# A change to a kernel

A Trainium2 kernel in Tile. Each change is traced through the code before it is run; then its result is given, and at the end why.

## The inputs

From the reference program:

~~~python
D_MODEL = 1024
BATCH = 1
SEQ = 256
DEPTH = 2
GRID_W = 64
CTX_LEN = 256
N_MIXERS = 2
N_A_LAYERS = (DEPTH + 1) // 2
N_B_LAYERS = DEPTH // 2
N_DENSE_LAYERS = (DEPTH + 1) // 2
N_MOE_LAYERS = DEPTH // 2
EPS = 1e-6
NEG_BIG = -1e30
HG_HEADS = 8
HG_DK = 128
HG_DV = D_MODEL // HG_HEADS
HG_FDIM = HG_HEADS * HG_DK
HG_IN_DIM = 3 * HG_FDIM + 2 * D_MODEL
HG_CHUNK = 32
SW_HEADS = 16
SW_KV_HEADS = 4
SW_GROUP = SW_HEADS // SW_KV_HEADS
SW_HEAD_DIM = 64
SW_Q_DIM = SW_HEADS * SW_HEAD_DIM
SW_KV_DIM = SW_KV_HEADS * SW_HEAD_DIM
SW_WINDOW = 128
SW_BLOCK = 128
ROPE_THETA = 10000.0
D_FF = 2816
N_EXPERTS = 8
TOP_K = 2
D_EXPERT = 3584
kernel_name = 'hybrid_hgrn2_swa_moe_diffusion_trunk'
_drawn_inputs = setup_inputs
def setup_inputs(seed: int = 0) -> dict:
    key = jax.random.key(seed)
    ks = jax.random.split(key, 20)
    d = D_MODEL
    nrm = lambda k, shape, s: jax.random.normal(k, shape, jnp.float32) * s
    return {
        'x': nrm(ks[0], (BATCH, SEQ, d), 1.0),
        'c': nrm(ks[1], (BATCH, d), 1.0),
        'ctx': nrm(ks[2], (BATCH, CTX_LEN, d), 1.0),
        'c_ctx': nrm(ks[3], (d,), 1.0),
        'w_mod': nrm(ks[4], (DEPTH, d, 6 * d), 0.5 * d ** -0.5),
        'b_mod': nrm(ks[5], (DEPTH, 6 * d), 0.01),
        'hg_w_in': nrm(ks[6], (N_A_LAYERS, d, HG_IN_DIM), d ** -0.5),
        'hg_lb_logits': nrm(ks[7], (N_A_LAYERS, 2, HG_FDIM), 1.0),
        'hg_norm_w': 1.0 + nrm(ks[8], (N_A_LAYERS, HG_DV), 0.1),
        'hg_w_out': nrm(ks[9], (N_A_LAYERS, d, d), d ** -0.5),
        'sw_w_qkv': nrm(ks[10], (N_B_LAYERS, d, SW_Q_DIM + 2 * SW_KV_DIM), d ** -0.5),
        'sw_q_norm': 1.0 + nrm(ks[11], (N_B_LAYERS, SW_HEAD_DIM), 0.1),
        'sw_k_norm': 1.0 + nrm(ks[12], (N_B_LAYERS, SW_HEAD_DIM), 0.1),
        'sw_sink': nrm(ks[13], (N_B_LAYERS, SW_HEADS), 1.0),
        'sw_w_out': nrm(ks[14], (N_B_LAYERS, SW_Q_DIM, d), SW_Q_DIM ** -0.5),
        'ff_w_gate_up': nrm(ks[15], (N_DENSE_LAYERS, d, 2 * D_FF), d ** -0.5),
        'ff_w_down': nrm(ks[16], (N_DENSE_LAYERS, D_FF, d), D_FF ** -0.5),
        'moe_router': nrm(ks[17], (N_MOE_LAYERS, d, N_EXPERTS), d ** -0.5),
        'moe_w_gate_up': nrm(ks[18], (N_MOE_LAYERS, N_EXPERTS, d, 2 * D_EXPERT), d ** -0.5),
        'moe_w_down': nrm(ks[19], (N_MOE_LAYERS, N_EXPERTS, D_EXPERT, d), D_EXPERT ** -0.5),
    }
def setup_inputs(seed=0):
    import zlib
    import numpy as np
    out = dict(_drawn_inputs(seed))
    spreads = {}
    factors = {'sw_q_norm': 8.0, 'sw_k_norm': 8.0, 'sw_sink': 8.0}
    for name, (base, spread) in spreads.items():
        noise = np.random.default_rng([zlib.crc32(name.encode()), seed]).standard_normal(out[name].shape)
        drawn = base * np.exp(spread * noise) if base else spread * noise
        out[name] = jnp.asarray(drawn.astype(out[name].dtype))
    for name, factor in factors.items():
        out[name] = (out[name] * factor).astype(out[name].dtype)
    return out
~~~

## The kernel

This version passes the check below. Parts that the changes do not touch are left out, as marked.

~~~python
from contextlib import ExitStack, nullcontext
import numpy as np
import concourse.bass as bass
import concourse.tile as tile
from concourse import mybir
F32 = mybir.dt.float32
F32R = mybir.dt.float32r
I32 = mybir.dt.int32
U32 = mybir.dt.uint32
AF = mybir.ActivationFunctionType
ALU = mybir.AluOpType
AX = mybir.AxisListType
PSUM = bass.MemoryType.PSUM
P = 128
D = 1024
KB = D // P
NT = 512
NCTX = 256
EPS = 1e-6
HEADS = 8
LEVELS = (1, 2, 4, 8, 16, 32, 64)
FB = 22
SW_H = 16
NE = 8
DE = 3584
EB = DE // P
EC = DE // 512
BIG = 3.0e38
HALF = (slice(0, NCTX), slice(NCTX, NT))
PE_MOD1 = (10, 11)
DVE_MOD1 = tuple(c for c in range(24) if c // 2 not in PE_MOD1)
def view(ap, off, dims):
    return bass.AP(tensor=ap.tensor, offset=ap.offset + off, ap=[list(ap.ap[0])] + [list(d) for d in dims])
class Trunk:
    def __init__(self, tc, ctx, ins, out):
        self.tc, self.nc, self.ins, self.out, self.ctx = tc, tc.nc, ins, out, ctx
        self.const = ctx.enter_context(tc.tile_pool(name="const", bufs=1))
        self.stream = ctx.enter_context(tc.tile_pool(name="stream", bufs=2))
        self.psum = ctx.enter_context(ExitStack())
        self.resident = ctx.enter_context(ExitStack())
        self.hp, self.xp = (self.pool(ctx, n, "right") for n in ("hp", "xp"))
        self.work = self.pool(self.resident, "work", "right")
        self.slots = {"raw": [(self.stream, 4)], "whi": [(self.stream, 2)], "wlo": [(self.stream, 2)]}
        self.turn = {"raw": 0, "whi": 0, "wlo": 0}
    def pool(self, es, name, side=None):
        return es.enter_context(self.tc.tile_pool(name=name, bufs=1, side=side, reuse_waits="tile"))
    def banks(self, **tags):
        self.psum.close()
        self.ps = self.psum.enter_context(self.tc.tile_pool(name="ps", bufs=1, space=PSUM, reuse_waits="tile"))
        self.tags = tags
    def bank(self, tag):
        return self.ps.tile([P, NT], F32, name="ps_" + tag, tag=tag, bufs=self.tags[tag])
    def more(self, pool, **bufs):
        for tag, n in bufs.items():
            self.slots[tag].append((pool, n))
            self.turn[tag] = 0
    def slot(self, tag, dtype):
        at = self.turn[tag]
        self.turn[tag] = (at + 1) % sum(n for _, n in self.slots[tag])
        for pool, n in self.slots[tag]:
            if at < n:
                if pool is None:
                    return self.x[:, 0].rearrange("p k n -> p (k n)")
                return pool.tile([P, 2048], dtype, name=tag, tag=tag, bufs=n)
            at -= n
    def fewer(self):
        for tag in self.slots:
            self.slots[tag] = self.slots[tag][:1]
            self.turn[tag] = 0
    def raw(self, src, n, pieces=(0,)):
        t = self.slot("raw", F32)
        m = n // len(pieces)
        for i in pieces:
            self.nc.sync.dma_start(t[:, i * m:(i + 1) * m], src[:, i * m:(i + 1) * m])
        return t[:, :n]
    def split_into(self, hi, lo, x, pieces=(0,)):
        m = x.shape[1] // len(pieces)
        for i in pieces:
            at = slice(i * m, (i + 1) * m)
            self.nc.scalar.activation(hi[:, at], x[:, at], AF.Copy)
            self.nc.vector.tensor_tensor(lo[:, at], x[:, at], hi[:, at].bitcast(F32), op=ALU.subtract)
    def weights(self, src, n, pool=None, pieces=(0,), loads=(0,)):
        r = self.raw(src, n, loads)
        if pool:
            hi, lo = (pool.tile([P, 2048], F32R, name=t, tag=t, bufs=2) for t in ("ohi", "olo"))
        else:
            hi, lo = self.slot("whi", F32R), self.slot("wlo", F32R)
        self.split_into(hi[:, :n], lo[:, :n], r, pieces)
        return hi[:, :n], lo[:, :n]
    def mm3(self, out, l, r, first, last):
        mm = self.nc.tensor.matmul
        mm(out, l[0], r[0], start=first, stop=False)
        mm(out, l[0], r[1], start=False, stop=False)
        mm(out, l[1], r[0], start=False, stop=last)
    def keep_warm(self, t, x, n):
        for _ in range(n):
            self.nc.tensor.matmul(t[:, :x.shape[1]], self.ones, x, start=True, stop=True)
    def setup(self):
        nc = self.nc
        c = self.const
        self.ident = c.tile([P, P], F32, name="ident")
        nc.sync.dma_start(self.ident, self.ins["ident"])
        ct = c.tile([P, KB, 2], F32, name="ct")
        nc.sync.dma_start(ct, self.ins["cT"])
        self.x = self.xp.tile([P, 2, KB, 256], F32, name="x")
        for d in range(0, KB, 2):
            nc.sync.dma_start(self.x[:, :, d:d + 2], self.ins["xT"][:, :, d:d + 2])
        self.bmod = c.tile([P, 2, 48], F32, name="bmod")
# ... lines 109 to 111 left out
        self.ones = c.tile([P, P], F32, name="ones")
        nc.vector.memset(self.ones, 1.0)
        self.cs = c.tile([P, KB, 32], F32, name="cs")
        nc.vector.memset(self.cs, 0.0)
        sg = c.tile([P, KB, 2], F32, name="sg")
        nc.scalar.activation(sg, ct, AF.Sigmoid)
        nc.vector.tensor_tensor(self.cs[:, :, 0:2], ct, sg, op=ALU.mult)
        self.warm = c.tile([P, 2], F32, name="warm")
        nc.vector.memset(self.warm, EPS)
        self.sqacc, self.rstd = [None, None], [None, None]
        self.h = [self.hp.tile([P, KB, NT], F32R, name=n) for n in ("hhi", "hlo")]
        self.mod = [c.tile([P, 48, 2], F32, name=f"mod{i}") for i in range(2)]
    def modulation(self, layer, cc, tag="a"):
        nc = self.nc
        part = self.bank(tag)
        for kh in range(2):
            w = self.raw(self.ins["wmod0"][cc - 1, kh] if layer == 0 else self.ins["wmod1"][PE_MOD1.index(cc), kh], 2048).rearrange("p (k n) -> p k n", k=4)
            for j in range(4):
                nc.tensor.matmul(part[32 * j:32 * j + 32, :], self.cs[:, kh * 4 + j, :], w[:, j, :],
                                 start=(kh == 0), stop=(kh == 1), tile_position=(0, 32 * j))
        psb = self.work.tile([P, NT], F32, name="psb", tag="psb", bufs=2)
        nc.scalar.copy(psb, part)
        def finish():
            tr = self.bank(tag)
            for f in range(4):
                nc.tensor.transpose(tr[:, f * P:(f + 1) * P], psb[:, f * P:(f + 1) * P], self.ident)
            m = self.mod[layer][:, cc * 4:cc * 4 + 4, :]
            nc.vector.tensor_reduce(m, tr.rearrange("p (f j m) -> p f m j", f=4, j=4)[:, :, 0:2, :], axis=AX.X, op=ALU.add)
            self.modbias(layer, cc * 4, 4)
        return finish
    def modulation_block(self, d, tag):
# ... lines 143 to 147 left out
        psb = self.work.tile([P, NT], F32, name="psb", tag="psb", bufs=2)[:, :256]
        nc.scalar.copy(psb, part)
        def finish():
            tr = self.bank(tag)[:, :256]
            for f in range(2):
                nc.tensor.transpose(tr[:, f * P:(f + 1) * P], psb[:, f * P:(f + 1) * P], self.ident)
            m = self.mod[0][:, 2 * d:2 * d + 2]
            nc.vector.tensor_reduce(m, tr.rearrange("p (f j m) -> p f m j", f=2, j=4)[:, :, 0:2, :], axis=AX.X, op=ALU.add)
            self.modbias(0, 2 * d, 2)
        return finish
    def modbias(self, layer, f, n):
        m = self.mod[layer][:, f:f + n, :]
        b = self.bmod[:, layer, f:f + n].unsqueeze(2).to_broadcast([P, n, 2])
        self.nc.vector.tensor_tensor(m, m, b, op=ALU.add)
    def modulation1(self, n):
        nc = self.nc
        c = DVE_MOD1[n]
        w = self.raw(self.ins["wmod1t"][n], 2048).rearrange("p (b k) -> p b k", b=2)
        for b in range(2):
            for who in range(2):
                nc.vector.scalar_tensor_tensor(self.junk, w[:, b], 1.0, self.crow[:, who], op0=ALU.mult, op1=ALU.mult,
                                               accum_out=self.mod[1][:, 2 * c + b, who:who + 1])
        self.modbias(1, 2 * c, 2)
    def mcol(self, layer, part, d, who):
        f = 2 * d + part if layer == 0 and part < 2 else part * 8 + d
        return self.mod[layer][:, f, who:who + 1]
    def squares(self, d, s, first=0, last=KB - 1):
        nc = self.nc
        sq = self.norm_tile()
        if d == last:
            self.preload(self.sqacc[s][:, 0:1])
        nc.scalar.activation(sq, self.x[:, s, d], AF.Square)
        if d == first:
            self.sqacc[s] = sq
        else:
            nc.vector.tensor_tensor(self.sqacc[s], self.sqacc[s], sq, op=ALU.add)
    def preload(self, x):
        self.nc.scalar.activation(self.warm[:, 1:2], x, AF.Abs_reciprocal_sqrt)
    def normalizer(self, s):
        ssq = self.bank("c")[:, :256]
        self.nc.tensor.matmul(ssq, self.ones, self.sqacc[s], start=True, stop=True)
        self.rstd[s], ms, tmp = (self.norm_tile() for _ in range(3))
        self.rsqrt(self.rstd[s], ssq, 1.0 / D, ms, tmp)
    def norm_tile(self):
        return self.work.tile([P, 256], F32, name="norm", tag="norm", bufs=6)
    def rsqrt(self, out, x, scale, ms, tmp):
        nc = self.nc
        nc.scalar.activation(out, x, AF.Abs_reciprocal_sqrt, scale=scale, bias=self.warm[:, 0:1])
        nc.vector.tensor_scalar(ms, x, scale, EPS, op0=ALU.mult, op1=ALU.add)
        nc.vector.tensor_tensor(tmp, out, out, op=ALU.mult)
        nc.vector.scalar_tensor_tensor(tmp, tmp, -0.5, ms, op0=ALU.mult, op1=ALU.mult)
        nc.vector.scalar_tensor_tensor(out, tmp, 1.5, out, op0=ALU.add, op1=ALU.mult)
    def modulated(self, layer, part, s, blocks=range(KB)):
        nc = self.nc
        hi, lo = self.h
        for d in blocks:
            u = self.norm_tile()
            scale, shift = self.mcol(layer, part + 1, d, 1 - s), self.mcol(layer, part, d, 1 - s)
            nc.vector.scalar_tensor_tensor(u, self.x[:, s, d], scale, self.rstd[s], op0=ALU.mult, op1=ALU.mult)
            nc.scalar.activation(hi[:, d, HALF[s]], u, AF.Identity, bias=shift)
            nc.vector.scalar_tensor_tensor(lo[:, d, HALF[s]], u, shift, hi[:, d, HALF[s]].bitcast(F32), op0=ALU.add, op1=ALU.subtract)
    def residual(self, layer, part, d, y, s):
        x = self.x[:, s, d]
        self.nc.vector.scalar_tensor_tensor(x, y, self.mcol(layer, part, d, 1 - s), x, op0=ALU.mult, op1=ALU.add)
    def hgrn2(self):
        nc, ins = self.nc, self.ins
        with ExitStack() as es:
# ... lines 215 to 217 left out
            masks = vp.tile([P, 5, 32], mybir.dt.uint8, name="masks")
            normw = vp.tile([P, P], F32, name="normw")
            V, G = [None] * 4, [None] * 4
            def tok_major(src, c):
                acc = [self.bank("a") for _ in range(2)]
                w = [t.rearrange("p (k n) -> p k n", k=KB) for t in self.weights(src[c], 2048)]
                for i in range(4):
                    for k in range(KB):
                        self.mm3(acc[i // 2][:, i % 2 * 256:i % 2 * 256 + 256], [t[:, k, i * P:(i + 1) * P] for t in h],
                                 [t[:, k, :] for t in w], k == 0, k == KB - 1)
                return acc
            def begin():
                with ExitStack() as es_st:
# ... lines 231 to 233 left out
                    rstd, tmp = (st.tile([P, NT], F32, name=n) for n in ("rstd", "tmp"))
                    square = lambda: st.tile([P, NT], F32, name="sq", tag="sq", bufs=5)
# ... lines 236 to 246 left out
                    xn = st.tile([P, KB, NT], F32, name="xn")
                    for s in range(2):
# ... lines 249 to 254 left out
                        nc.vector.tensor_tensor(xn[:, 0, at], self.x[:, s, 0], r, op=ALU.mult)
                    both = lambda t: t.rearrange("p (s n) -> p s n", s=2)
                    va = [self.bank(t) for t in "aabb"]
                    acc = [self.bank("a") for _ in range(3)]
                    cols = lambda d: (slice(d % 2 * 640, d % 2 * 640 + 256), slice(d % 2 * 640 + 256, d % 2 * 640 + 640))
                    def ready(d):
                        nonlocal r, w
# ... lines 262 to 273 left out
                        for at in (wv, wh):
                            nc.scalar.activation(w[0][:, at], r[:, at], AF.Copy)
                            made = (nc.vector if d else nc.gpsimd).tensor_tensor(w[1][:, at], r[:, at], w[0][:, at].bitcast(F32), op=ALU.subtract)
                        if d == 0:
                            nc.vector.tensor_tensor(both(xn[:, 1]), self.x[:, :, 1], both(rstd), op=ALU.mult)
# ... lines 279 to 287 left out
                    for d in range(KB):
                        now = [[t[:, at] for t in w] for at in cols(d)]
                        more = d == 0 or d % 2 == 1 and d < KB - 1
                        if more:
                            finish = self.modulation_block(1, "c") if d == 0 else self.modulation(0, (d + 1) // 2, "c")
                        for i in range(4):
                            self.mm3(va[i][:, :256], [t[:, d, i * P:(i + 1) * P] for t in h], now[0], d == 0, d == KB - 1)
# ... lines 295 to 300 left out
                    V[0] = vp.tile([P, 4, 256], F32, name="V", tag="V", bufs=2)
# ... lines 302 to 307 left out
            def values(c):
                V[c] = vp.tile([P, 4, 256], F32, name="V", tag="V", bufs=2)
                for i, a in enumerate(tok_major(ins["wv"], c)):
                    nc.scalar.copy(V[c][:, 2 * i:2 * i + 2].rearrange("p a b -> p (a b)"), a)
            def out_gate(c):
                G[c] = hw.tile([P, 4, 256], F32, name="G", tag="G", bufs=4)
                for i, a in enumerate(tok_major(ins["wg"], c)):
                    sg = hw.tile([P, NT], F32, name="gsg", tag="sig", bufs=4)
                    nc.scalar.activation(sg, a, AF.Sigmoid)
                    nc.vector.tensor_tensor(sg, a, sg, op=ALU.mult)
                    nc.gpsimd.tensor_tensor(G[c][:, 2 * i:2 * i + 2].rearrange("p a (h v) -> p (a h) v", h=2),
                                            sg.rearrange("p (h v) -> p h v", h=4),
                                            normw.unsqueeze(1).to_broadcast([P, 4, P]), op=ALU.mult)
            def project(hd):
                acc = [self.bank("a") for _ in range(3)]
                for kh in range(2):
                    w = [t.rearrange("p (k n) -> p k n", k=4) for t in self.weights(ins["whead"][hd, kh], 1536)]
                    for k in range(4):
                        kk = kh * 4 + k
                        for j in range(3):
                            self.mm3(acc[j], [t[:, k, j * P:(j + 1) * P] for t in w], [t[:, kk, :] for t in h], kk == 0, kk == KB - 1)
                return acc
            def gates(hd, acc):
                q = hw.tile([P, NT], F32, name="q", tag="q", bufs=2)
                F = hw.tile([P, 2, NT], F32, name="F", tag="F", bufs=1)
                K = hw.tile([P, 2, NT], F32, name="K", tag="K", bufs=2)
                Q = hw.tile([P, 2, NT], F32, name="Q", tag="Q", bufs=2)
                sg = hw.tile([P, NT], F32, name="qsg", tag="sig", bufs=4)
                nc.scalar.activation(sg, acc[0], AF.Sigmoid)
                nc.vector.tensor_tensor(q, acc[0], sg, op=ALU.mult)
                for dr in range(2):
                    z = acc[1 + dr]
                    nc.scalar.activation(F[:, 1 - dr], z, AF.Sigmoid)
                    kg = hw.tile([P, NT], F32, name="ksg", tag="sig", bufs=4)
# ... lines 342 to 347 left out
                kk = hw.tile([P, NT], F32, name="kk", tag="sig", bufs=4)
                nc.gpsimd.tensor_tensor(kk, K[:, 0], K[:, 1], op=ALU.add)
                return q, kk, F, K, Q
            def levels(hd, q, kk, T, K, Q):
                S = hw.tile([P, 4, P], F32, name="S", tag="S", bufs=2)
                near = hw.tile([P, 4, 32], F32, name="near", tag="near", bufs=2)
                def blocks(keys, queries, m):
                    sp = self.bank("b")
                    for i in range(4):
                        for j in range(P // m):
                            nc.tensor.matmul(sp[m * j:m * j + m, i * m:(i + 1) * m], keys[:, i * P + m * j:i * P + m * j + m], queries(i, j),
                                             start=True, stop=True, tile_position=(0, m * j))
                    return sp[:, :4 * m].rearrange("p (i t) -> p i t", i=4)
                nc.scalar.copy(near, blocks(kk, lambda i, j: q[:, i * P + 32 * j:i * P + 32 * j + 32], 32))
                A, O = K[:, 0], K[:, 1]
                for li, b in enumerate(LEVELS):
                    L, nb = NT // b, 256 // b
                    if b < 32:
                        sp = blocks(A, lambda i, j: view(Q, i * P + 32 * j, [[2 * b, 16 // b], [NT + b, 2], [1, b]]), 32)
                    else:
                        sp = blocks(A, lambda i, j: Q[:, 1 - j % 2, i * P + b * (j ^ 1):i * P + b * (j ^ 1) + b], b)
                        for j in range(P // b):
                            nc.scalar.copy(S[b * j:b * j + b, :, b * (j ^ 1):b * (j ^ 1) + b], sp[b * j:b * j + b])
                    T2 = hw.tile([P, 2, L // 2], F32, name=f"T{2 * b}", tag=f"T{2 * b}", bufs=1)
                    with self.tc.issue_after(self.gated):
                        nc.vector.tensor_tensor(T2, view(T, 0, [[L, 2], [2, nb]]), view(T, 1, [[L, 2], [2, nb]]), op=ALU.mult)
                    A2 = hw.tile([P, NT], F32, name="A", tag="A", bufs=2)
                    if b < 64:
# ... lines 376 to 379 left out
                        for off, t in ((0, L + 1), (3 * b, 2)):
                            sd = [[4 * b, h], [1, b]]
                            nc.vector.tensor_tensor(view(A2, off, sd), view(A, off, sd), view(T, t, [[4, h], [0, b]]), op=ALU.mult)
                    else:
                        dd = [[P, 4], [1, 64]]
                        nc.gpsimd.tensor_copy(view(A2, 64, dd), view(O, 64, dd))
# ... lines 386 to 394 left out
                    A, T = A2, T2
                return S, T, (A, O)
            def states(hd, K, T):
                cols = slice(hd % 2 * P, hd % 2 * P + P)
                st = hw.tile([P, 2, 3, P], F32, name="st", tag="st", bufs=2)
                before = [{}, {}]
                for dr, order in ((0, (0, 1, 2, 3)), (1, (1, 0, 3, 2))):
# ... lines 402 to 405 left out
                    kt = hw.tile([P, 3 * P], F32, name="kt", tag="kt", bufs=1)
# ... lines 407 to 410 left out
                    for j in range(3):
                        i = order[j]
                        if j == 0:
                            nc.vector.tensor_copy(st[:, dr, 0], kv[:, :P])
                        else:
                            nc.vector.scalar_tensor_tensor(st[:, dr, j], st[:, dr, j - 1], T[:, 1 - dr, i:i + 1],
                                                           kv[:, j * P:(j + 1) * P], op0=ALU.mult, op1=ALU.add)
                        before[dr][order[j + 1]] = st[:, dr, j]
                return before
            def readout(hd, S, Q, before):
# ... lines 421 to 423 left out
                for i in range(4):
# ... lines 425 to 429 left out
                    for n, (l, r) in enumerate(terms):
                        nc.tensor.matmul(o[:, tok], l, r, start=(n == 0), stop=(n == len(terms) - 1))
                ss = hw.tile([P, 4, 4], F32, name="ss", tag="ss", bufs=2)
                sq = hw.tile([P, NT], F32, name="osq", tag="sig", bufs=4)
# ... lines 434 to 437 left out
                for i in range(4):
                    tok = slice(i * P, (i + 1) * P)
                    nc.vector.scalar_tensor_tensor(g[:, i, cols], o[:, tok], ss[:, 1, i:i + 1], g[:, i, cols], op0=ALU.mult, op1=ALU.mult)
            def turn(hd):
                tp = self.bank("b")
                for i in range(4):
                    nc.tensor.transpose(tp[:, i * P:(i + 1) * P], G[hd // 2][:, i, hd % 2 * P:hd % 2 * P + P], self.ident)
                self.split_into(h[0][:, hd], h[1][:, hd], tp)
            done, late = [], []
            acc = begin()
            lg = vp.tile([P, 2, HEADS], F32, name="lg")
            nc.sync.dma_start(lg, ins["lb"])
            ex = vp.tile([P, 2, HEADS], F32, name="lex")
            lb = vp.tile([P, 2, HEADS], F32, name="lbd")
            om = vp.tile([P, 2, HEADS], F32, name="lom")
# ... lines 453 to 461 left out
            for hd in range(HEADS):
                S, T, K = levels(hd, *g)
                Q = g[4]
# ... lines 465 to 470 left out
                if hd in (1, 3, 6):
                    values(hd // 2 + 1 if hd < 6 else 3)
                if hd == HEADS - 1:
                    for i in range(HEADS - 2):
                        turn(i)
                    done += [self.modulation(0, c) for c in (8, 9)]
                before = states(hd, K, T)
# ... lines 478 to 485 left out
            for i in (HEADS - 2, HEADS - 1):
                turn(i)
    def outproj(self, src, layer, halves, ahead, at, done):
        with ExitStack() as es:
            ow = self.pool(es, "ow") if len(halves) > 1 else None
            w, y = {}, {}
            def take(d, s, ks):
                if d // 2 not in w:
                    w[d // 2] = [t.rearrange("p (k n) -> p k n", k=KB) for t in self.weights(src[d // 2], 2048, ow if d > 3 else None, range(4))]
                if ks[0] == 0:
                    y[d, s] = self.bank("a")[:, :256]
                for k in ks:
                    self.mm3(y[d, s], [t[:, k, d % 2 * P:d % 2 * P + P] for t in w[d // 2]], [t[:, k, at[s]] for t in self.h], k == 0, k == KB - 1)
                if ks[-1] == KB - 1:
                    self.residual(layer, 2, d, y[d, s], s)
                    done(d, s)
            for d, s in ahead:
                take(d, s, range(KB - 2))
            for s in halves:
                for d in range(KB):
                    take(d, s, range(KB - 2, KB) if (d, s) in ahead else range(KB))
                yield s
    def dense(self):
        nc, ins = self.nc, self.ins
        with ExitStack() as es:
# ... lines 511 to 521 left out
            self.crow = fw.tile([P, 2, D], F32, name="crow")
            self.junk = fw.tile([P, D], F32, name="junk")
# ... lines 524 to 527 left out
            def products(gu, w, cols):
                for j in range(2):
                    for k in range(KB):
                        self.mm3(gu[j][:, cols], [t[:, k, j * P:(j + 1) * P] for t in w], [t[:, k, cols] for t in h], k == 0, k == KB - 1)
            def act(gu):
                sg = fw.tile([P, NT], F32, name="sg", tag="sg", bufs=2)
                nc.scalar.activation(sg, gu[0], AF.Silu)
                nc.vector.tensor_tensor(sg, gu[1], sg, op=ALU.mult)
                hi, lo = (fw.tile([P, NT], F32R, name=n, tag=n, bufs=12) for n in ("ahi", "alo"))
                self.split_into(hi, lo, sg)
                return hi, lo
            def chunk(f):
                return [t.rearrange("p (k n) -> p k n", k=KB) for t in self.weights(ins["ffgu"][f], 2048)]
            def down(g, acts):
                for c in range(4):
                    w = [t.rearrange("p (k n) -> p k n", k=KB) for t in self.weights(ins["ffd"][g, c], 2048)]
                    for j in range(2):
                        d = 2 * c + j
                        y = self.bank("a")
                        for k in range(KB):
                            self.mm3(y, [t[:, k, j * P:(j + 1) * P] for t in w], acts[k], k == 0, k == KB - 1)
                        for s in range(2):
                            self.residual(0, 5, d, y[:, HALF[s]], s)
            def last_down(acts):
                nb = len(acts)
                w = {}
                def take(c, s, first, last):
                    for j in range(2):
                        d = 2 * c + j
                        y = self.bank("a")[:, :256]
                        for k in range(nb):
                            self.mm3(y, [t[:, j * P:(j + 1) * P] for t in w[c][k]], [t[:, HALF[s]] for t in acts[k]], k == 0, k == nb - 1)
                        self.residual(0, 5, d, y, s)
                        self.squares(d, s, first, last)
                for c in (2, 3, 0, 1):
                    if c < 2:
                        r = self.raw(ins["ffd"][2, c][:, :nb * 256], nb * 256)
                        w[c] = []
                        for q in range(nb // 2):
                            hi, lo = (fw.tile([P, NT], F32R, name=n, tag=n, bufs=12) for n in ("ahi", "alo"))
                            self.split_into(hi, lo, r[:, q * NT:(q + 1) * NT])
                            w[c] += [(hi[:, :256], lo[:, :256]), (hi[:, 256:], lo[:, 256:])]
                    else:
                        t = self.weights(ins["ffd"][2, c][:, :nb * 256], nb * 256)
                        w[c] = [[u[:, k * 256:(k + 1) * 256] for u in t] for k in range(nb)]
# ... lines 573 to 584 left out
            for f in range(2, FB):
                gu = [self.bank("a") for _ in range(2)]
                products(gu, chunk(f), slice(0, NT))
                acts.append(act(gu))
                if f < 2 + len(DVE_MOD1):
                    self.modulation1(f - 2)
                if f in (7, 15):
# ... lines 592 to 601 left out
    def keys(self, s):
        for b in range(2):
            for k in range(KB):
                self.mm3(self.ka[b][:, HALF[s]], [t[:, k, b * P:(b + 1) * P] for t in self.kv[0]], [t[:, k, HALF[s]] for t in self.h], k == 0, k == KB - 1)
    def values(self, s):
        va = self.bank("a")
        for i in range(2):
            for k in range(KB):
                self.mm3(va[:, i * 256:(i + 1) * 256], [t[:, k, (2 * s + i) * P:(2 * s + i + 1) * P] for t in self.h],
                         [t[:, k, :] for t in self.kv[1]], k == 0, k == KB - 1)
        return va
    def attention(self):
        nc, ins = self.nc, self.ins
        with ExitStack() as es:
            h = self.h
            self.more(self.pool(self.ctx, "early"), raw=5)
            aw = self.pool(es, "aw")
            cst = aw.tile([P, 4, 256], F32, name="cst")
            nc.sync.dma_start(cst, ins["attc"])
# ... lines 621 to 623 left out
            vec = aw.tile([P, 20], F32, name="vec")
            nc.sync.dma_start(vec, ins["attv"])
            qnw, knw, sink = vec[:, 0:1], vec[:, 1:2], vec[:, 4:20]
            nsink = aw.tile([P, 16], F32, name="nsink")
            nc.vector.tensor_scalar(nsink, sink, -1.0, None, op0=ALU.mult)
            def normed(ps, out, w, first):
# ... lines 630 to 632 left out
                nc.scalar.activation(sq, ps, AF.Square)
                turned, rest = raw[:, first * 256:], 2 - first
                rot = self.bank("c")[:, :rest * 256]
                nc.tensor.matmul(rot, perm, turned, start=True, stop=True)
                ss = self.bank("c")
                nc.tensor.matmul(ss, bd, sq, start=True, stop=True)
                cos3, sin3 = (c.unsqueeze(1).to_broadcast([P, rest, 256]) for c in (cos, sin))
                raw3, rot3 = (c.rearrange("p (r n) -> p r n", n=256) for c in (turned, rot))
                nc.gpsimd.tensor_tensor(raw3, raw3, cos3, op=ALU.mult)
                nc.vector.tensor_tensor(out[:, first:], rot3, sin3, op=ALU.mult)
                nc.gpsimd.tensor_tensor(raw3, raw3, out[:, first:], op=ALU.add)
                self.rsqrt(rs, ss, 1.0 / 64, ms, sq)
                nc.vector.tensor_tensor(out, *(c.rearrange("p (r n) -> p r n", n=256) for c in (raw, rs)), op=ALU.mult)
            nat = (slice(0, 64), slice(64, P))
            K = aw.tile([P, 2, 2, NT], F32R, name="K")
            Klo = aw.tile([P, 2, NT], F32R, name="Klo")
            V = aw.tile([P, 4, 256], F32, name="V")
            Q = {}
            short = lambda: aw.tile([P, 2, 256], F32, name="qk", tag="qk", bufs=2)
            self.keys(1)
            for b in range(2):
                k = short()
                normed(self.ka[b], k, knw, 1)
                k = k.rearrange("p a b -> p (a b)")
                for half in range(2):
                    for rows in nat:
                        nc.scalar.activation(K[rows, b, half], k[nat[half]], AF.Copy)
                    nc.vector.tensor_tensor(Klo[nat[half], b], k[nat[half]], K[nat[half], b, half].bitcast(F32), op=ALU.subtract)
            self.va.append(self.values(1))
            for s in range(2):
                nc.scalar.copy(V[:, 2 * s:2 * s + 2].rearrange("p a b -> p (a b)"), self.va[s])
            def queries(c):
                w = [t.rearrange("p (k n) -> p k n", k=KB) for t in self.weights(ins["swq"][c], 2048)]
                acc = self.bank("a")
                for b in range(2):
                    for k in range(KB):
                        self.mm3(acc[:, b * 256:(b + 1) * 256], [t[:, k, b * P:(b + 1) * P] for t in w], [t[:, k, HALF[1]] for t in h], k == 0, k == KB - 1)
                q = short()
                normed(acc, q, qnw, 0)
                Q[c] = aw.tile([P, 2, 2, 256], F32R, name="Q", tag="Q", bufs=2)
                for half in range(2):
                    hi = Q[c][nat[half], :, half]
                    nc.scalar.activation(hi, q[nat[half]], AF.Copy)
                    nc.vector.tensor_tensor(Q[c][nat[1 - half], :, half], q[nat[half]], hi.bitcast(F32), op=ALU.subtract)
            turns = iter(range(1000))
            place = lambda: self.x[:, 0].rearrange("p k n -> p (k n)")[:, next(turns) % 4 * NT:][:, :NT]
            def scores(j, i):
                out = []
                st = aw.tile([P, 5, 2], F32, name="st", tag="st", bufs=4)
                mx, nm, sm, es, rd = (st[:, q] for q in range(5))
                for half in range(2):
                    s = self.bank("a")
                    q = Q[j // 2][:, j % 2, half, i * P:(i + 1) * P]
                    nc.tensor.matmul(s, q, K[:, j // 4, half], start=True, stop=False)
                    nc.tensor.matmul(s, q[nat[half]], Klo[nat[half], j // 4], start=False, stop=True)
                    part = slice(NT - P, NT) if i == 0 else slice(NCTX, NCTX + P)
                    nc.vector.tensor_tensor(s[:, part], s[:, part], cap[i], op=ALU.min)
                    nc.vector.reduce_max(mx[:, half:half + 1], s, axis=AX.X)
                    out.append(s)
                nc.vector.scalar_tensor_tensor(nm, mx, -0.125, nsink[:, 2 * j:2 * j + 2], op0=ALU.mult, op1=ALU.min)
                for half, s in enumerate(out):
                    out[half] = place()
                    nc.scalar.activation(out[half], s, AF.Exp, bias=nm[:, half:half + 1], scale=0.125, accum_out=sm[:, half:half + 1])
                nc.vector.tensor_tensor(es, sink[:, 2 * j:2 * j + 2], nm, op=ALU.add)
                nc.scalar.activation(es, es, AF.Exp)
                nc.vector.tensor_tensor(rd, sm, es, op=ALU.add)
                nc.vector.reciprocal(rd, rd)
                for half, p in enumerate(out):
                    nc.vector.tensor_scalar(p, p, rd[:, half:half + 1], None, op0=ALU.mult)
                return out
            def turned(ps):
                out = []
                for half, p in enumerate(ps):
                    tp = self.bank("b")
                    for t in range(4):
                        nc.tensor.transpose(tp[:, t * P:(t + 1) * P], p[:, t * P:(t + 1) * P], self.ident)
                    pt = aw.tile([P, NT], F32, name="pt", tag="pt", bufs=4)
                    nc.scalar.copy(pt, tp)
                    out.append(pt)
                return out
            ob = [None]
            def mix(j, i, pts):
                if i == 0:
                    ob[0] = self.bank("c")
                for t in range(4):
                    for half in range(2):
                        kv = 2 * (j // 4) + half
                        nc.tensor.matmul(ob[0][64 * half:64 * half + 64, i * P:(i + 1) * P], V[:, t, kv * 64:(kv + 1) * 64],
                                         pts[half][:, t * P:(t + 1) * P], start=(t == 0), stop=(t == 3), tile_position=(0, 64 * half))
                if i == 1:
                    self.split_into(h[0][:, j, HALF[0]], h[1][:, j, HALF[0]], ob[0][:, :256])
            units = [(j, i) for j in range(KB) for i in range(2)]
            soft, turn = {}, {}
            queries(0)
            for n in range(len(units) + 2):
                if n % 4 == 0 and n < 12:
                    queries(n // 4 + 1)
                if n in (2, 6):
                    self.modulation(1, PE_MOD1[n // 4], "b")()
                if n < len(units):
                    soft[n] = scores(*units[n])
                if 0 < n <= len(units):
                    turn[n - 1] = turned(soft.pop(n - 1))
                if n > 1:
                    mix(*units[n - 2], turn.pop(n - 2))
    def row(self, part, tag):
        nc = self.nc
        dg = [self.work.tile([P, NT], F32, name="dg", tag="psb", bufs=2) for _ in range(2)]
        for c in range(2):
            col = self.mod[1][:, part * 8 + 4 * c:part * 8 + 4 * c + 4, 0:1]
            nc.vector.tensor_tensor(dg[c].rearrange("p (k n) -> p k n", k=4), self.ident.unsqueeze(1).to_broadcast([P, 4, P]),
                                    col.to_broadcast([P, 4, P]), op=ALU.mult)
        def finish(out):
            ps = [self.bank(tag) for _ in range(2)]
            for c in range(2):
                nc.tensor.matmul(ps[c], self.ones, dg[c], start=True, stop=True)
            def take():
                for c in range(2):
                    nc.scalar.copy(out[:, c * NT:(c + 1) * NT], ps[c])
            return take
        return finish
    def experts(self):
        nc, tc, ins = self.nc, self.tc, self.ins
        with ExitStack() as es:
            rp = self.pool(self.resident, "rp", "right")
            cst = rp.tile([P, 2, P], F32, name="moec")
            nc.sync.dma_start(cst, ins["moec"][:, :2])
            tri = cst[:, 0]
            lower = rp.tile([P, NE, NE], mybir.dt.uint8, name="lower")
            nc.vector.tensor_copy(lower, cst[:, 1, :64].rearrange("p (a b) -> p a b", a=8))
            rt = rp.tile([P, KB, NE], F32, name="rt")
            nc.sync.dma_start(rt, ins["router"])
            ew = self.pool(es, "ew")
            iota = ew.tile([P, P], F32, name="iota")
# ... lines 767 to 770 left out
            acc = ew.tile([P, 2, D], F32, name="acc")
            rs = rp.tile([P, 2, KB, NE], F32, name="rs")
            for n, part in enumerate((4, 3)):
                nc.vector.tensor_tensor(rs[:, n], rt, self.mod[1][:, part * 8:part * 8 + 8, 0:1].to_broadcast([P, KB, NE]), op=ALU.mult)
            sr = rp.tile([P, NE], F32, name="sr")
# ... lines 776 to 778 left out
            base = rp.tile([P, NE], F32, name="base")
            nc.vector.tensor_copy(base, ps[:, :NE])
            lg = [self.bank("c"), self.bank("c")]
            ssq = rp.tile([P, 2, 4], F32, name="ssq")
# ... lines 783 to 804 left out
            rstd = ew.tile([P, 2], F32, name="rstd")
            small = rp.tile([P, 3, 2], F32, name="small")
            nc.vector.tensor_reduce(small[:, 0], ssq, axis=AX.X, op=ALU.add)
            self.rsqrt(rstd, small[:, 0], 1.0 / D, small[:, 1], small[:, 2])
            part = lambda t, c, i: t[:, i, 4 * c:4 * c + 4]
            ax = lambda c, i: acc[:, i, c * NT:(c + 1) * NT].rearrange("p (d n) -> p d n", d=4)
            def high(c, i):
                nc.scalar.activation(part(th, c, i), ax(c, i), AF.Copy, scale=rstd[:, i:i + 1])
            def low(c, i):
                nc.vector.scalar_tensor_tensor(part(tl, c, i), ax(c, i), rstd[:, i:i + 1], part(th, c, i).bitcast(F32), op0=ALU.mult, op1=ALU.subtract)
            for i in range(2):
                high(0, i)
            u = self.work.tile([P, NT], F32, name="yn", tag="psb", bufs=2).rearrange("p (d n) -> p d n", d=4)
# ... lines 818 to 820 left out
            logit = ew.tile([P, 2, NE], F32, name="logit")
# ... lines 822 to 825 left out
            cmp = rp.tile(sh, F32, name="cmp")
            ge = rp.tile(sh, F32, name="ge")
            rank = ew.tile([P, 2, NE], F32, name="rank")
# ... lines 829 to 832 left out
            sel = ew.tile([P, 3, 2, NE], F32, name="sel")
# ... lines 834 to 840 left out
            slot = ew.tile([P, 2, 2, NE], F32, name="slot")
# ... lines 842 to 844 left out
            def weigh():
                for r in range(2):
                    nc.vector.tensor_scalar(sel[:, r], rank, float(r), None, op0=ALU.is_equal)
                top = ew.tile([P, 4, 2], F32, name="top")
                pick = ew.tile([P, 2, NE], F32, name="pick")
# ... lines 850 to 852 left out
                mx = ew.tile([P, 2], F32, name="mx")
# ... lines 854 to 865 left out
                most = ew.tile([P, 2 * NE + 1], F32, name="most")
# ... lines 867 to 869 left out
                nc.vector.tensor_copy(mosti, most[:, 2 * NE:])
            turns = iter(range(1000))
            def spare():
                at = D + next(turns) % 2 * NT
                return rest[:, at:at + NT]
            self.resident.close()
            ex = self.pool(es, "ex")
            def onehot(e, over):
                hot = ew.tile([P, 2, P], F32R, name="hot", tag="hot", bufs=1)
                for i in range(2):
                    made = nc.vector.tensor_scalar(hot[:, i], iota, slot[:, over, i, e:e + 1], None, op0=ALU.is_equal)
                return hot, made.ins
            def gather(hot, e):
                xe = [t[:, :, e % 2 * P:e % 2 * P + P] for t in self.h]
                for c in range(4):
# ... lines 885 to 889 left out
                    if c % 2 == 0:
                        room = spare().rearrange("p (c k n) -> p c k n", c=2, k=2)
                    u = room[:, c % 2]
                    for k in range(2):
# ... lines 894 to 899 left out
                hotT = ex.tile([P, 2 * P], F32R, name="hotT", tag="hotT", bufs=2)
                nc.scalar.activation(hotT, tp[:, :2 * P], AF.Copy)
                return xe, hotT
            def first():
                hot, routed = onehot(0, 0)
                with tc.issue_after(routed):
                    for i in range(2):
                        high(1, i)
                        low(1, i)
                    early.append(self.weights(ins["moegu"][0, 0, 0, 1], 2048, pieces=range(4)))
                return gather(hot, 0), early
            def up(e, c, xe, early=()):
                gu = [self.bank("a") for _ in range(2)]
                for j in range(2):
                    for kh in range(2):
                        at = range(4) if (e, c, j) == (NE - 1, EC - 1, 1) else (0,)
                        if early and not j:
                            w = early[kh]
                        else:
                            with tc.issue_after(self.gathered) if early else nullcontext():
                                w = self.weights(ins["moegu"][e, c, j, kh], 2048, pieces=at, loads=at)
                        w = [t.rearrange("p (k n) -> p k n", k=4) for t in w]
                        for k in range(4):
                            kk = kh * 4 + k
                            self.mm3(gu[j], [t[:, kk] for t in xe], [t[:, k, :] for t in w], kk == 0, kk == KB - 1)
                sg = spare()
                nc.scalar.activation(sg, gu[0], AF.Silu)
                self.mark = nc.vector.tensor_tensor(sg, gu[1], sg, op=ALU.mult).ins
                return sg
            def turned(sg):
                t = self.bank("c")
                for k in range(4):
                    nc.tensor.transpose(t[:, k * P:(k + 1) * P], sg[:, k * P:(k + 1) * P], self.ident)
                hi = ex.tile([P, NT], F32R, name="eahi", tag="eahi", bufs=4)
                lo = ex.tile([P, NT], F32R, name="ealo", tag="ealo", bufs=4)
                self.split_into(hi, lo, t)
                return hi, lo
            def down(e, c, act, y, qs):
                for q in qs:
                    at = (0, 2, 1, 3) if e == NE - 1 and c >= EC - 2 else (0,)
                    w = [t.rearrange("p (k n) -> p k n", k=2) for t in self.weights(ins["moed"][e, c, q], 2048, pieces=at, loads=at)]
                    for n in range(2):
                        for k in range(2):
                            f = 2 * q + k
                            self.mm3(y[n], [t[:, f * P:(f + 1) * P] for t in act], [t[:, k, n * NT:(n + 1) * NT] for t in w],
                                     c == 0 and f == 0, c == EC - 1 and f == 3)
            def finished(y):
                out = []
                for n in range(2):
                    yg = spare()
                    nc.vector.tensor_tensor(yg, y[n], gf[:, n * NT:(n + 1) * NT], op=ALU.mult)
                    hi, lo = (ex.tile([P, NT], F32R, name=t, tag=t, bufs=4) for t in ("eahi", "ealo"))
                    self.split_into(hi, lo, yg)
                    out.append((hi, lo))
                return out
            def scatter(e, hotT, ys):
                for n, (hi, lo) in enumerate(ys):
                    cols = slice(n * NT, (n + 1) * NT)
                    for i in range(2):
                        o = self.bank("a")
                        nc.tensor.matmul(o, hotT[:, i * P:(i + 1) * P], hi, start=True, stop=False)
                        nc.tensor.matmul(o, hotT[:, i * P:(i + 1) * P], lo, start=False, stop=True)
                        nc.vector.scalar_tensor_tensor(acc[:, i, cols], o, gate[:, i, e:e + 1], acc[:, i, cols], op0=ALU.mult, op1=ALU.add)
                        if e == NE - 1:
                            nc.sync.dma_start(self.out[0, i * P:(i + 1) * P, cols], acc[:, i, cols])
            def run(over, ready, early=()):
                work = [(e, c) for e in range(NE) for c in range(EC)]
                left, y, due = None, None, None
                for e, c in work + [(NE, 0)]:
                    if c == 0:
                        now, ready = ready, None
                    act = up(e, c, now[0], early if (e, c) == (0, 0) else ()) if e < NE else None
                    if act is not None and not left:
                        act = turned(act)
                    if (e, c) == (0, 0) and not over:
                        with tc.issue_after(self.mark):
# ... lines 976 to 979 left out
                    if left:
# ... lines 981 to 984 left out
                        if e < NE:
                            act = turned(act)
                        down(pe, pc, pact, y, (1,))
                        if pc == EC - 1:
# ... lines 989 to 994 left out
            gate, mosti = ew.tile([P, 2, NE], F32, name="gate"), ew.tile([P, 1], I32, name="mosti")
# ... lines 996 to 999 left out
    def run(self):
        self.setup()
        self.hgrn2()
        self.dense()
        self.attention()
        self.experts()
def layout(inp):
    f = lambda n: np.asarray(inp[n], np.float32) if np.asarray(inp[n]).dtype == np.float32 else np.asarray(inp[n])
    ca = np.ascontiguousarray
    a = {}
# ... lines 1010 to 1015 left out
    a["wmod0f"] = ca(wm[:, :, :, :4].reshape(KB, P, 2, 2, P).transpose(2, 1, 0, 3, 4)).reshape(2, P, 2048)
    a["wmod1"] = ca(f("w_mod")[1].reshape(2, 4, P, 12, 512)[:, :, :, PE_MOD1].transpose(3, 0, 2, 1, 4)).reshape(len(PE_MOD1), 2, P, 2048)
    a["wmod1t"] = ca(f("w_mod")[1].reshape(D, 24, 2, P)[:, DVE_MOD1].transpose(1, 3, 2, 0)).reshape(len(DVE_MOD1), P, 2048)
    a["crow"] = ca(np.stack([f("c")[0], f("c_ctx")]))
    bm = f("b_mod").reshape(2, 48, P)
# ... lines 1021 to 1048 left out
    vec[:, 0] = np.tile(f("sw_q_norm")[0], 2)
    vec[:, 1] = np.tile(f("sw_k_norm")[0], 2)
# ... lines 1051 to 1056 left out
    ang = np.tile(np.concatenate([row, row, col, col], 1), (1, 2)).T
    attc = np.zeros((P, 4, 256), np.float32)
    attc[:, 0], attc[:, 1] = np.cos(ang), np.sin(ang)
    for r in range(P):
        first = r % 32 < 16
        attc[r + 16 if first else r - 16, 2, r] = -1.0 if first else 1.0
    attc[:, 2, P:] = (s[:, None] // 64 == s[None] // 64)
    attc[:, 3, :P] = np.where(s[None] <= s[:, None], BIG, -1e30)
# ... lines 1065 to 1077 left out
def kernel(**inputs):
    import concourse.bacc as bacc
    from concourse.bass_utils import run_bass_kernel_spmd
    nc = bacc.Bacc("TRN2", target_bir_lowering=False, num_devices=1)
    arrays = layout(inputs)
    ins = {n: nc.dram_tensor(n, a.shape, mybir.dt.from_np(a.dtype), kind="ExternalInput").ap() for n, a in arrays.items()}
    out = nc.dram_tensor("out", (1, 256, D), F32, kind="ExternalOutput").ap()
    with tile.TileContext(nc) as tc, ExitStack() as ctx:
        Trunk(tc, ctx, ins, out).run()
    r = run_bass_kernel_spmd(nc, [arrays], core_ids=[0])
    return r.results[0]["out"]
~~~

## The check

Each version is built for the chip and then run in the instruction-level simulator with its race detector on. The run must end, and the outputs must be finite and agree with the reference within bounds. A version can fail by a data race, a semaphore race, a deadlock, NaN or inf, wrong values, a read of memory that it has not written, or a refusal by the build. The simulator fills memory that was never written with NaN and refuses most reads of bytes that still belong to an earlier tile. Tile gives a tile its slot at its first write; tiles of one tag take their slots in the order in which the code first writes them, while other ready work may be reordered; a deadlock over slots is found when the kernel is built.

## Change 1, to the kernel above

~~~diff
--- before.py
+++ after.py
@@ -648,7 +648,7 @@
             Klo = aw.tile([P, 2, NT], F32R, name="Klo")
             V = aw.tile([P, 4, 256], F32, name="V")
             Q = {}
-            short = lambda: aw.tile([P, 2, 256], F32, name="qk", tag="qk", bufs=2)
+            short = lambda: aw.tile([P, 2, 256], F32, name="qk", tag="qk", bufs=1)
             self.keys(1)
             for b in range(2):
                 k = short()
@@ -675,7 +675,10 @@
                     nc.scalar.activation(hi, q[nat[half]], AF.Copy)
                     nc.vector.tensor_tensor(Q[c][nat[1 - half], :, half], q[nat[half]], hi.bitcast(F32), op=ALU.subtract)
             turns = iter(range(1000))
-            place = lambda: self.x[:, 0].rearrange("p k n -> p (k n)")[:, next(turns) % 4 * NT:][:, :NT]
+            spare = self.x[:, 0].rearrange("p k n -> p (k n)")
+            def place():
+                n = next(turns) % 6
+                return spare[:, n * NT:(n + 1) * NT] if n < 4 else aw.tile([P, NT], F32, name="p", tag="p", bufs=2)
             def scores(j, i):
                 out = []
                 st = aw.tile([P, 5, 2], F32, name="st", tag="st", bufs=4)
@@ -724,17 +727,17 @@
             units = [(j, i) for j in range(KB) for i in range(2)]
             soft, turn = {}, {}
             queries(0)
-            for n in range(len(units) + 2):
+            for n in range(len(units) + 3):
                 if n % 4 == 0 and n < 12:
                     queries(n // 4 + 1)
                 if n in (2, 6):
                     self.modulation(1, PE_MOD1[n // 4], "b")()
                 if n < len(units):
                     soft[n] = scores(*units[n])
-                if 0 < n <= len(units):
-                    turn[n - 1] = turned(soft.pop(n - 1))
-                if n > 1:
-                    mix(*units[n - 2], turn.pop(n - 2))
+                if 1 < n < len(units) + 2:
+                    turn[n - 2] = turned(soft.pop(n - 2))
+                if n > 2:
+                    mix(*units[n - 3], turn.pop(n - 3))
     def row(self, part, tag):
         nc = self.nc
         dg = [self.work.tile([P, NT], F32, name="dg", tag="psb", bufs=2) for _ in range(2)]
~~~

### Trace

1. Hunks in the diff's order.
   - `short`: tag `qk` in pool `aw` falls from `bufs=2` to `bufs=1` (shape [P, 2, 256] F32, 2048 bytes per slot).
   - `place`: four slices of `self.x[:, 0]` become six places. Numbers 0 to 3 are slices of `spare`; 4 and 5 are new tiles of tag `p` in `aw`, [P, 512] F32, `bufs=2`.
   - Loop: 19 trips instead of 18. `turned` now runs two trips after `scores`, `mix` three. Touched tags: `p`, `pt`, `st`, `Q`, PSUM `a`, `b`, `c`.

2. Tag `qk` with one slot, key side. For b = 0, `normed(self.ka[b], k, knw, 1)` first writes `out[:, first:]`, then all of `out`. The readers after `normed` are the `K[rows, b, half]` copies on ScalarE and the `Klo` subtraction on VectorE, all written before the second `k = short()`. For b = 1, the first write waits for those readers. Does any of them need something from b = 1? They read `k` of b = 0 and write `K` and `Klo`, which have one tile each and disjoint b indices. No cycle arises; only overlap is lost.

3. Tag `qk`, query side. `q = short()` in `queries(0)` waits for the `k` of b = 1, whose readers stand earlier. Its own readers after `normed`, `nc.scalar.activation(hi, q[nat[half]], AF.Copy)` and the subtract into `Q[c]`, end inside the same call. `Q` keeps `bufs=2`: `queries(2)` at n = 4 reuses `Q[0]`'s slot. `Q[0]` serves j = 0, 1, units 0 to 3, and `scores` still runs at n = unit, so its last matmuls stand in trip 3. For n = 8, `queries(3)` reuses `Q[1]`, last read by unit 7 in trip 7. The slot is free in code order.

4. Places by hand. Each `scores` takes two numbers. Unit 0: 0, 1. Unit 1: 2, 3. Unit 2: 4, 5, hence two `p` tiles. Unit 3: 0, 1 again. Unit 3 is written in trip 3; `turned(soft.pop(0))` runs in trip 2, so its transposes are the reads before that write. In the middle, unit 8 takes 16 % 6 = 4 and 17 % 6 = 5, and the preceding `p` owner is unit 5, transposed in trip 7, ahead of trip 8. Last, unit 15 takes 30 % 6 = 0 and 1; unit 12 held them and was transposed in trip 14. With the old four slices and the longer skew, unit 2 would have struck unit 0 before its transpose; six places are exactly three units times two.

5. First writes of a `p` tile. `nc.scalar.activation(out[half], s, AF.Exp, ... accum_out=...)` fills all 512 columns before `tensor_scalar(p, p, rd...)` and the transposes read them. ScalarE may write SBUF in F32, and TensorE reads the tile as an ordinary [P, 128] block, as from `self.x`. `spare[:, n * NT:(n + 1) * NT]` ends at 2048, the width of 8 times 256. The inner `n` in `place` is local and does not disturb the loop's `n`.

6. Loop ends. `turned` runs when 1 < n < 18, for units 0 to 15. `mix` runs for n = 3 to 18, units 0 to 15. In trip 18 neither `scores` nor `turned` runs, and `turn.pop(15)` finds what trip 17 stored. At n = 2, `turned(0)` runs and `mix` does not. Every pop has an entry.

7. Tag `pt`, `bufs=4`. Trip n writes the two `pt` of unit n-2 and then reads those of unit n-3. Two units times two is four. In trip 5, unit 3 needs unit 1's slots, and `mix` of unit 1 stood in trip 4. The distance between `turned` and `mix` is still one trip. Tag `st` is read only within `scores`.

8. PSUM `c`, where the shift changes parity. `ob[0] = self.bank("c")` is taken by even units, now at odd n: unit 0 at n = 3, unit 1 finishing it at n = 4. `queries(2)` opens trip 4 and takes two `c` banks in `normed`, so `ob[0]` is now held across it; formerly trip 3 had closed it. Can this lock? The bank count for this phase is not printed. With two banks, `rot` takes the free one; its only reader is the `rot3 * sin3` product into `qk`, whose single slot is already free by step 3. Then `ss` takes that bank.

9. The other side of that question: does finishing `ob[0]` depend on `queries(2)`? `mix` of unit 1 reads `V` and `pts` from `turned(1)` in trip 3, adds no new bank, and its split writes `h` at `HALF[0]`, while `queries` reads `HALF[1]`. Nothing there comes from `queries(2)`. Even if `rot` or `ss` had to wait for that bank, the releasing work is ready and may be ordered ahead. Trip 8 repeats this with units 4 and 5. No circular wait is found, though the unseen count leaves a small risk.

10. Tags `a` and `b`. Each `scores` takes two `a` banks, freed by the two exponentials; none is held to `turned`. `turned` takes `b` banks, each copied out at once, and the modulation calls at n = 2 and 6 take and release `b` before that trip's `turned`.
    Accumulation in `ob[0]`: the two halves write partitions 0-63 and 64-127, separate quadrants, and the i = 1 groups start after the i = 0 groups ended. The Trainium skill says a start matmul clears only written-bits, not data, so the i = 0 columns survive for the split.

11. Data in `self.x[:, 0]`. The same 2048 columns serve as before, in the same order of first use, and the accesses stay ordered by the tile. Could an unseen temporary in `normed` lie there? At n = 4 the passing loop already held unit 3 in slices 2 and 3 across `queries(2)`, so a use of the whole row would have spoiled it. Now units 2 and 3 are held: `p` tiles and slices 0, 1. A use of slices 0 or 1 only would be a new collision, but the declaration of `raw`, `sq`, `ms`, `rs` is left out and cannot be claimed.

12. Space. `aw` grows by 2 x 2048 and shrinks by 2048: net 2048 bytes. Visible sum before: const about 3340, stream 65536, `h` 32768, `x` 16384, work 10240, early 40960, together about 169228. `aw`: `cst` 4096, `vec` and `nsink` 160, K 8192, Klo 4096, V 4096, qk 4096, Q 8192, `st` 256, `pt` 8192, together 41376. That gives about 210604; after the change about 212652, against about 212,800. It fits by some 150 bytes in the visible sum. `normed`'s temporaries and the setup lines are left out, so the total cannot be formed exactly. With `qk` left at two slots the visible sum would be about 214700, over the limit.

13. Weighing. Places, skew, `pt`, `Q` and the loop ends all come out exact. The riskiest new access is the `p` tile of unit 5, closed by `turned(soft.pop(n - 2))` for unit 2 in trip 4. Remaining doubts are the SBUF total and, less, the `c` banks across `queries`. The forecast is a pass.

Verdict before the run: it passes the check (chance of passing: 83 in 100).

### Result

The version passed the check.

## Why change 1 passed

A near version deadlocked:

~~~text
DeadlockException: Deadlock detected!
Tile psb_8394 (needed by I-8395, InstTensorCopy from kernel.py::133) is waiting for a slot of tag 'psb' (without tag= or offset=, a tile's tag is its name) of pool 'work' (bufs=2); all of that tag's slots are held by p_8348, p_8350.
Tile raw_9743 (needed by I-9744, InstDMACopy from kernel.py::74) is waiting for a slot of tag 'raw' (without tag= or offset=, a tile's tag is its name) of pool 'stream' (bufs=4); all of that tag's slots are held by raw_9491, raw_9509, raw_9567, raw_9585.
[cut]
~~~

From that version to this one:

~~~diff
--- before.py
+++ after.py
@@ -649,5 +649,5 @@
             V = aw.tile([P, 4, 256], F32, name="V")
             Q = {}
-            short = lambda: aw.tile([P, 2, 256], F32, name="qk", tag="qk", bufs=2)
+            short = lambda: aw.tile([P, 2, 256], F32, name="qk", tag="qk", bufs=1)
             self.keys(1)
             for b in range(2):
@@ -679,5 +679,5 @@
             def place():
                 n = next(turns) % 6
-                return spare[:, n * NT:(n + 1) * NT] if n < 4 else self.work.tile([P, NT], F32, name="p", tag="psb", bufs=2)
+                return spare[:, n * NT:(n + 1) * NT] if n < 4 else aw.tile([P, NT], F32, name="p", tag="p", bufs=2)
             def scores(j, i):
                 out = []
~~~

The riskiest place is a softmax tile held from `scores` until `turned`, two trips later, with `self.modulation(1, PE_MOD1[n // 4], "b")()` between them. In this version `aw.tile([P, NT], F32, name="p", tag="p", bufs=2)` gives these tiles a tag that nothing else in the printed code writes. Unit 5 fills both slots in trip 5, `turned` reads them in trip 7, and unit 8 is the next writer in trip 8.

The near version put the same tiles in `self.work` under `tag="psb"`, the tag of the modulation's own `psb`. The message shows a `psb` waiting while `p_8348` and `p_8350` hold both slots. No `p` tile precedes the call at n = 2, so the blocked call is likely the one at n = 6 and the holders those of unit 5. Their release needs `turned` in trip 7, whose `self.bank("b")` tiles are first written after the modulation's `tr`; `tr` needs the transposes of `psb`, which needs the slot. The printed code gives this cycle; the message names only the waiting tiles and the holders of the slots. The `raw` wait is likely a consequence.

The deciding rule is that tiles of one tag are first written in code order, so a later tile cannot pass the one that is blocked. The check states it. In the kernel before the change, the softmax results lay only in `self.x[:, 0]`, so no `p` tile took a `psb` slot.

The trace in hindsight. The forecast was right. Step 4 named owners of tag `p`, unit 2, unit 5 and unit 8, and set the `turned` of unit 5 before unit 8; step 13 did the same for unit 2 before unit 5. Step 10 placed the modulation's `b` banks before that trip's `turned`, but did not remark that the call falls between the write and the read of unit 5. Steps 8 and 9 rested on an unprinted bank count for `c`, step 11 on unprinted temporaries of `normed`, and step 12 on a partial sum. The pass settles these three doubts for the build and the simulator; a chip run was not run.

To carry over. When a longer skew makes a tile live across another call, check whether that call writes a tile of the same tag before the holder's last reader, and whether that reader needs PSUM banks of a tag the blocked call takes first.
